# A change to a kernel

A Trainium2 kernel in Tile. Each change is traced through the code before it is run; then its result is given, and at the end why.

## The inputs

From the reference program:

~~~python
D_MODEL = 2048
BATCH = 1
SEQ = 256
DEPTH = 1
DEC_BATCH = 8
DEC_SEQ = 8
PAST_LEN = 2048
PAGE_SIZE = 128
GLA_HEADS = 4
GLA_DK = D_MODEL // 2 // GLA_HEADS
GLA_DV = D_MODEL // GLA_HEADS
GLA_GATE_RANK = 16
GLA_GATE_TAU = 16.0
GLA_CHUNK = 64
SSD_INNER = 2 * D_MODEL
SSD_HEAD_DIM = 64
SSD_HEADS = SSD_INNER // SSD_HEAD_DIM
SSD_GROUPS = 8
SSD_HPG = SSD_HEADS // SSD_GROUPS
SSD_STATE = 128
SSD_CONV = 4
SSD_CONV_DIM = SSD_INNER + 2 * SSD_GROUPS * SSD_STATE
SSD_CHUNK = 64
D_FF = ((8 * D_MODEL // 3 + 255) // 256) * 256
N_ADA = 6
EPS = 1e-6
SPLIT_SIZES = (GLA_HEADS * GLA_DK, GLA_HEADS * GLA_DK, GLA_HEADS * GLA_DV, GLA_HEADS * GLA_DV,
               GLA_GATE_RANK, SSD_INNER, SSD_CONV_DIM, SSD_HEADS, 2 * D_MODEL)
N_IN = sum(SPLIT_SIZES)
kernel_name = "hybrid_gla_ssd_adaln_decoder_step"
_first_inputs = setup_inputs
_narrow_inputs = setup_inputs
~~~

The reference program's inputs, by name, type and shape:

~~~text
x_prompt: float32 [1, 256, 2048]
x_sample: float32 [8, 8, 2048]
c_prompt: float32 [1, 2048]
c_sample: float32 [8, 2048]
state_gla: float32 [1, 8, 4, 256, 512]
state_ssm: float32 [1, 8, 64, 64, 128]
state_conv: float32 [1, 8, 3, 6144]
w_ada: float32 [1, 2048, 12288]
b_ada: float32 [1, 12288]
w_in: float32 [1, 2048, 20560]
w_gla_gate: float32 [1, 16, 1024]
b_gla_gate: float32 [1, 1024]
gla_norm: float32 [1, 512]
w_gla_proj: float32 [1, 2048, 2048]
conv_w: float32 [1, 4, 6144]
conv_b: float32 [1, 6144]
dt_bias: float32 [1, 64]
A_log: float32 [1, 64]
d_skip: float32 [1, 64]
ssd_norm: float32 [1, 4096]
w_ssd_proj: float32 [1, 4096, 2048]
w_mix_out: float32 [1, 2048, 2048]
w_ffn_in: float32 [1, 2048, 11264]
w_ffn_out: float32 [1, 5632, 2048]
final_norm: float32 [2048]
~~~

## The kernel

This version passes the check below. Parts that the changes do not touch are left out, as marked.

~~~python
from contextlib import ExitStack
import numpy as np
import concourse.bass as bass
import concourse.bacc as bacc
import concourse.tile as tile
from concourse import mybir
from concourse.bass_utils import run_bass_kernel_spmd
F32 = mybir.dt.float32
F32R = mybir.dt.float32r
I32 = mybir.dt.int32
AF = mybir.ActivationFunctionType
ALU = mybir.AluOpType
PSUM = bass.MemoryType.PSUM
DRAM = bass.MemoryType.DRAM
D = 2048
NT = 320
NP = 256
NS = 64
KT = 16
EPS = 1e-6
GH = 4
NG = 8
FFC = (8, 8, 6)
ADA_ORDER = [1, 5, 2, 6, 3, 7] + list(range(8, 24))
NQ = 21
N_S = 10
N_ST = 10
N_N = 5
GATE_Q = 1
FLUSH = 2
SPARE = (8, 16)
AHEAD0 = 4
AHEAD = 4
NORM_SLOTS = (2, 5)
S_AHEAD = 2
GLA_ORDER = ("i5", "i7", "p0", "i6", "i8", "p1", "i10", "i9", "p2", "i11")
C_MASK = 0
C_SEL = 448
C_ROW = 512
C_N = 516
E_ONES = 0
E_IDENT = 128
E_BA = 256
E_N = 352
V_GN = 0
V_SN = 4
V_FN = 36
V_DS = 52
V_CB = 84
V_CW = 132
V_N = 324
def hybrid_kernel(tc, ctx, a, o):
    nc = tc.nc
    V, S, G = nc.vector, nc.scalar, nc.gpsimd
    const = ctx.enter_context(tc.tile_pool(name="const", bufs=1))
    stage = ctx.enter_context(tc.tile_pool(name="stage", bufs=2))
    pool = ctx.enter_context(tc.tile_pool(name="pool", bufs=1))
    psum = ctx.enter_context(tc.tile_pool(name="psum", bufs=1, space=PSUM))
    dram = ctx.enter_context(tc.tile_pool(name="dram", bufs=1, space=DRAM))
    ctx.enter_context(tc.manual_schedule(engines={mybir.EngineType.PE}))
    def qtile(dt=F32, name="q"):
        t = pool.tile([128, 4, NT], dt, tag="q", bufs=NQ, name=name)
        return t
    def stile(shape, dt=F32, name="s"):
        t = pool.tile(shape, dt, tag="s", bufs=N_S, name=name)
        return t
    def ntile(shape, dt=F32, name="n"):
        t = pool.tile(shape, dt, tag="n", bufs=N_N, name=name)
        return t
    def mm_ps():
        t = psum.tile([128, 512], F32, tag="mm", bufs=4, name="mm")
        return t
    def ax_ps(name="ax"):
        t = psum.tile([128, 512], F32, tag="ax", bufs=3, name=name)
        return t
    erl = const.tile([128, E_N], F32)
    cst = const.tile([128, C_N], F32)
    vec = const.tile([128, V_N], F32)
# ... lines 79 to 82 left out
    eps_t = const.tile([128, 1], F32)
    one_t = const.tile([128, 1], F32)
    mod = const.tile([128, 96, 9], F32)
    V.memset(eps_t, EPS)
    V.memset(one_t, 1.0)
    def tt(eng, out, in0, in1, op):
        return eng.tensor_tensor(out=out, in0=in0, in1=in1, op=op)
    def act(out, in_, func, **kw):
        return S.activation(out=out, in_=in_, func=func, **kw)
    class Tensor:
        last = None
        def matmul(self, *args, **kw):
            Tensor.last = nc.tensor.matmul(*args, **kw)
        def transpose(self, *args, **kw):
            Tensor.last = nc.tensor.transpose(*args, **kw)
    T = Tensor()
    def now(x):
        if Tensor.last is not None:
            after(x, Tensor.last)
        return x
    def after(x, y):
        tc.add_manual_dep(x.ins, y.ins.name, mybir.DependencyInfo(mybir.DependencyClass.NoSync, mybir.DependencyReason.DATA),
                          reason="take the buffer no earlier than its data")
    def split(hi, lo, src, eng=V):
        first = S.copy(hi, src)
        return first, tt(eng, lo, src, hi.bitcast(F32), ALU.subtract)
    class Background:
        def __init__(self):
            self.queue = []
            self.wait = 0
        def add(self, gen):
            self.queue.append(gen)
        def tick(self):
            if self.wait > 0:
                self.wait -= 1
                return
            if self.queue:
                try:
                    self.wait = next(self.queue[0]) or 0
                except StopIteration:
                    self.queue.pop(0)
        def drain(self):
            while self.queue:
                self.wait = 0
                self.tick()
    bg = Background()
    def load_raw(src, spare=False):
        if spare:
            raw = pool.tile([128, 1024], F32, tag="q", bufs=NQ, name="araw")
        else:
            raw = stage.tile([128, 1024], F32, tag="raw", bufs=4, name="raw")
        load = nc.sync.dma_start(raw, src)
        if spare:
            now(load)
        return raw
    def split_w(raw):
        whi = stage.tile([128, 1024], F32R, tag="whi", bufs=3, name="whi")
        wlo = stage.tile([128, 1024], F32R, tag="wlo", bufs=3, name="wlo")
        return (whi, wlo), split(whi, wlo, raw)
    class Stream:
        def __init__(self, plan):
            self.plan = plan
            self.raws = []
            self.parts = []
            self.used = 0
            self.hold = []
        def fetch(self, n):
            while len(self.raws) < min(self.used + n, len(self.plan)):
                name, i, q, h = self.plan[len(self.raws)]
                self.raws.append(load_raw(a[name][i, q, :, h * 1024:(h + 1) * 1024]))
        def ahead(self, n):
            self.fetch(n)
            while len(self.parts) < min(self.used + n, len(self.plan)):
                i = len(self.parts)
                part, ops = split_w(self.raws[i])
                self.parts.append(part)
                hold = self.hold.pop(0) if self.hold else None
                for x, y in zip(ops, hold or ()):
                    after(x, y)
        def take(self, name):
            assert self.plan[self.used] == name, (self.plan[self.used], name)
            self.ahead(1)
            self.used += 1
            return self.parts[self.used - 1]
    STAGES = ((0, (0,)), (0, (1,)), (1, (0, 1)), (2, (0, 1)), (3, (0, 1)))
    COLS = (1, 2, 4, 3, 0)
    def win(i):
        return [("w_in", i, q) for q in range(4)]
    def plan():
        p = []
        for w in GLA_ORDER:
            p += win(int(w[1:])) if w[0] == "i" else [("w_gp", int(w[1:]), n) for n in range(4)]
        for g in range(NG):
            base = 12 + 5 * (g // 2)
            if g % 2 == 0:
                p += win(base)
            p += win(base + 1 + 2 * (g % 2))
            p += win(base + 2 + 2 * (g % 2))
            p += [("w_gp", 3, n) for n in range(4)] if g == 0 else [("w_sp", g - 1, n) for n in range(4)]
        for c in range(4):
            p += win(32 + c)
            if c == 0:
                p += [("w_sp", NG - 1, n) for n in range(4)]
            p += win(36 + c)
        p += [("w_mix", n, q) for n in range(4) for q in range(4)]
        c0 = 0
        for nch in FFC:
            p += [("w_fi", c0 + c, q) for c in range(nch) for q in range(4)]
            p += [("w_fo", n, c0 // 2 + q) for n in range(4) for q in range(nch // 2)]
            c0 += nch
        return [("w_in", ci, q, h) for q, halves in STAGES for ci in COLS for h in halves] + [
            w + (h,) for w in p for h in range(2)]
    stream = Stream(plan())
    c_s = const.tile([128, KT, 32], F32)
    V.memset(c_s, 0.0)
    c_raw = stile([128, KT, 9], name="c_raw")
    nc.sync.dma_start(c_raw, a["cT"])
    act(c_s[:, :, 0:9], c_raw, AF.Silu)
    class Ada:
        def __init__(self):
            self.units = []
            for h in range(2):
                for c in (0, 4):
                    self.units += [(a["w_adf"][c // 4, h, u], c, 2 * h, 2, u) for u in range(2)]
            for j, c in enumerate(ADA_ORDER):
                self.units += [(a["w_ada"][j, q], c, 0, 4, q) for q in range(4)]
            self.loaded = []
            self.parts = []
            self.ps = None
            self.hold = None
        def load(self, small=False, spare=False):
            if self.units:
                src, c, b0, nb, q = self.units.pop(0)
                if small:
                    raws = []
                    for h in range(4):
                        raw = stile([128, 512], name="araw")
                        now(nc.sync.dma_start(raw, src[:, h * 512:(h + 1) * 512]))
                        raws.append(raw)
                else:
                    raws = [load_raw(src[:, h * 1024:(h + 1) * 1024], spare or c < 8) for h in range(2)]
                self.loaded.append((c, b0, nb, q, raws))
        def mm(self):
            self.flush()
            if not self.loaded:
                return
            c, b0, nb, q, raws = self.loaded.pop(0)
            if q == 0:
                t = psum.tile([128, 512], F32, tag="ad", bufs=1, name="ad")
# ... lines 232 to 235 left out
            for j in range(m):
                T.matmul(self.ps[32 * (j % 4):32 * (j % 4) + 32, :w], c_s[:, m * q + j, :],
                         raws[j // n][:, (j % n) * w:(j % n) * w + w], start=q == 0 and j < 4,
                         stop=q == nb - 1 and j >= m - 4, tile_position=(0, 32 * (j % 4)))
            if q == nb - 1:
                part = stile([128, 512], name="adap")
                S.copy(part[:, :w], self.ps[:, :w])
                self.parts.append((c, b0, nb, part))
        def flush(self):
            while self.parts:
# ... lines 246 to 252 left out
                src = pool.tile([128, nb, 9], F32, tag="ada", bufs=1, name="strips")
                V.tensor_reduce(out=src, in_=p2[:, 0:128 * nb].rearrange("p (a j m) -> p a m j", j=4, m=32)[:, :, 0:9],
                                axis=mybir.AxisListType.X, op=ALU.add)
                if c // 4 in (1, 4):
                    x = V.scalar_tensor_tensor(out=dst, in0=src, scalar=1.0, in1=bias, op0=ALU.add, op1=ALU.add)
                else:
                    x = tt(V, dst, src, bias, ALU.add)
                if self.hold:
                    after(x, self.hold)
                    self.hold = None
                if c // 4 == 2:
                    V.tensor_scalar(out=dst, in0=dst, scalar1=0.5, scalar2=None, op0=ALU.mult)
        def busy(self):
            return bool(self.units or self.loaded)
    ada = Ada()
    def block(ps, wh, wl, xh, xl, start, stop):
        T.matmul(ps, wh, xh, start=start, stop=False)
        T.matmul(ps, wh, xl, start=False, stop=False)
        T.matmul(ps, wl, xh, start=False, stop=stop)
    def quad_mm(pss, name, xq, first, last, evac, n_ada, apart, later):
# ... lines 273 to 275 left out
        for h in range(2):
            wh, wl = stream.take(name + (h,))
            for mb in range(4):
                for k2 in range(2):
                    kk = 2 * h + k2
                    c = k2 * 512 + mb * 128
                    block(pss[mb][:, :NT], wh[:, c:c + 128], wl[:, c:c + 128],
                          xh[:, kk], xl[:, kk], first and kk == 0, last and kk == 3)
                if mb == 0:
                    stream.ahead(1 if apart and last and h == 1 else S_AHEAD)
                if h == 0 and mb == 1 and later is not None:
                    later()
                if last and h == 1 and evac is not None:
                    evac(mb, pss)
                bg.tick()
        if n_ada:
            ada.mm()
    quad_no = [0]
    ada_every = [0]
    def gemm(names, quads, evac, apart=False):
        pss = [mm_ps() for _ in range(4)]
        n = len(names)
        for q in range(n):
            quad_no[0] += 1
            xq = quads(q) if callable(quads) else quads[q]
            quad_mm(pss, names[q], xq, q == 0, q == n - 1, evac,
                    1 if ada_every[0] and len(ada.units) > 4 and quad_no[0] % ada_every[0] == 0 else 0, apart,
                    (lambda: quads(q + 1)) if callable(quads) and q + 1 < n else None)
    def rstd_from(accs, n):
        ps = ax_ps("sum")
        for i, acc in enumerate(accs):
            T.matmul(ps[:, :NT], ones, acc, start=i == 0, stop=i == len(accs) - 1)
        r = ntile([128, NT], name="rstd")
        act(r, ps[:, :NT], AF.Sqrt, scale=1.0 / n, bias=eps_t)
        V.reciprocal(r, r)
        return r
    TOK = ((0, 0), (128, 0), (192, 64))
    def rstd_sums(ps, accs):
        for tb, (t0, _) in enumerate(TOK):
            for i, acc in enumerate(accs):
                T.matmul(ps[:, tb:tb + 1], acc[:, t0:t0 + 128], ones[:, 0:1], start=i == 0, stop=i == len(accs) - 1)
    def rstd_rows(ps, n):
        v = const.tile([128, 3], F32, name="v")
        act(v, ps[:, 0:3], AF.Sqrt, scale=1.0 / n, bias=eps_t)
        V.reciprocal(v, v)
        for tb, (t0, skip) in enumerate(TOK):
            T.matmul(ps[:, 64 + t0 + skip:192 + t0], v[:, tb:tb + 1].to_broadcast([128, 128]), ident[:, skip:],
                     start=True, stop=True)
        return ps[:, 64:64 + NT]
    def sqrt_table(x):
        after(S.preload_act_table_set("sqrt_and_others"), x)
    def sq_acc(acc, src, first, eng):
        if first:
            act(acc, src, AF.Square)
        else:
            s = ntile([128, NT], name="sq")
            act(s, src, AF.Square)
            tt(eng, acc, acc, s, ALU.add)
    def bc_seq(blk):
        return mod[:, blk, 1:9].unsqueeze(2).to_broadcast([128, 8, 8])
    def seqs(t):
        return t[:, NP:NT].rearrange("p (b t) -> p b t", t=8)
    def modulate(f, hi, lo, k, b_sc, b_sh):
        act(f[:, :NP], f[:, :NP], AF.Identity, scale=mod[:, b_sc + k, 0:1], bias=mod[:, b_sh + k, 0:1])
        fs = seqs(f)
        tt(V, fs, fs, bc_seq(b_sc + k), ALU.mult)
        tt(V, fs, fs, bc_seq(b_sh + k), ALU.add)
        return split(hi[:, k], lo[:, k], f)
    dt_tok = const.tile([128, 3, 64], F32)
    cs_tok = const.tile([128, 3, 64], F32)
    nd_tok = const.tile([128, 64], F32)
    dL_tok = const.tile([128, 2, 64], F32)
    dtL_tok = const.tile([64, 64], F32)
    xs_tok = const.tile([128, 512], F32)
    ws = const.tile([128, 8, 64], F32)
    w_pad = [xs_tok, ws]
    ecs_r = const.tile([128, 64], F32)
    ecs_all = const.tile([128, 64, 8], F32)
    cs_d = dram.tile([64, NT], F32)
    def ssd_prep(xd):
        c2 = stile([64, 448], name="cst2")
        now(nc.sync.dma_start(c2, a["cst2"]))
        ee = ntile([64, NT], name="ee")
        act(ee, xd, AF.Abs)
        act(ee, ee, AF.Exp, scale=-1.0)
        eA = const.tile([64, 1], F32)
        now(act(eA, dtv[:, 1:2], AF.Exp))
        zz = ntile([64, NT], name="zz")
        V.tensor_scalar(out=zz, in0=ee, scalar1=2.0, scalar2=None, op0=ALU.add)
        V.reciprocal(zz, zz)
        tt(V, zz, ee, zz, ALU.mult)
        z2 = ee
        tt(V, z2, zz, zz, ALU.mult)
        pp = ntile([64, NT], name="pp")
        V.tensor_scalar(out=pp, in0=z2, scalar1=1.0 / 15, scalar2=1.0 / 13, op0=ALU.mult, op1=ALU.add)
        for d in (11, 9, 7, 5, 3, 1):
            tt(V, pp, pp, z2, ALU.mult)
            V.tensor_scalar(out=pp, in0=pp, scalar1=1.0 / d, scalar2=None, op0=ALU.add)
        V.scalar_tensor_tensor(out=pp, in0=pp, scalar=2.0, in1=zz, op0=ALU.mult, op1=ALU.mult)
        dt = xd
        V.scalar_tensor_tensor(out=dt, in0=xd, scalar=0.0, in1=pp, op0=ALU.max, op1=ALU.add)
        dA = ee
        V.tensor_scalar(out=dA, in0=dt, scalar1=eA, scalar2=-1.0, op0=ALU.mult, op1=ALU.mult)
        cs = zz
        V.tensor_tensor_scan(out=cs, data0=c2[:, 0:NT], data1=dA, initial=0.0, op0=ALU.mult, op1=ALU.add)
        nc.sync.dma_start(cs_d, cs)
        nd = pp
        csp = cs[:, :NP].rearrange("p (c t) -> p c t", t=128)
        css = seqs(cs)
        tt(V, nd[:, :NP].rearrange("p (c t) -> p c t", t=128), csp,
           csp[:, :, 127:128].to_broadcast([64, 2, 128]), ALU.subtract)
        tt(V, seqs(nd), css, css[:, :, 7:8].to_broadcast([64, 8, 8]), ALU.subtract)
        dL = ee
        act(dL[:, 0:128], nd[:, 0:128], AF.Exp, scale=-1.0, bias=cs[:, 255:256])
        act(dL[:, 128:], nd[:, 128:], AF.Exp, scale=-1.0)
        dtL = ntile([64, 64], name="dtL")
        tt(V, dtL, dt[:, NP:], dL[:, NP:], ALU.mult)
        last = stile([64, 64, 8], name="last")
        tt(G, last, css[:, :, 7].unsqueeze(1).to_broadcast([64, 64, 8]),
           ident[0:64, 0:64].unsqueeze(2).to_broadcast([64, 64, 8]), ALU.mult)
        yield 24
        ps = ax_ps("prep")
        for tb in range(3):
            w = 128 if tb < 2 else 64
            T.transpose(ps[:w, 64 * tb:64 * tb + 64], dt[:, 128 * tb:128 * tb + w], ident[:64, :64])
            T.transpose(ps[:w, 192 + 64 * tb:256 + 64 * tb], cs[:, 128 * tb:128 * tb + w], ident[:64, :64])
        V.tensor_copy(dt_tok[:, 0:2].rearrange("p a b -> p (a b)"), ps[:, 0:128])
        V.tensor_copy(dt_tok[0:64, 2], ps[0:64, 128:192])
        V.tensor_copy(cs_tok[:, 0:2].rearrange("p a b -> p (a b)"), ps[:, 192:320])
        V.tensor_copy(cs_tok[0:64, 2], ps[0:64, 320:384])
        yield 4
        ps = ax_ps("prep")
        T.transpose(ps[:, 0:64], nd[:, 0:128], ident[:64, :64])
        for tb in range(2):
            T.transpose(ps[:, 64 + 64 * tb:128 + 64 * tb], dL[:, 128 * tb:128 * tb + 128], ident[:64, :64])
        T.transpose(ps[0:64, 192:256], dtL, ident[:64, :64])
        T.matmul(ps[:, 320:384], c2[:, 320:448], cs_tok[0:64, 2], start=True, stop=True)
        V.tensor_copy(nd_tok, ps[:, 0:64])
# ... lines 414 to 420 left out
    def stack_stationary(R):
        hs = stile([96, 4, 128], F32R, name="hs")
        tt(G, hs, R.bitcast(F32).unsqueeze(1).to_broadcast([96, 4, 128]),
           row.unsqueeze(2).to_broadcast([96, 4, 128]), ALU.mult)
        return hs
    def quarter(i):
        return slice(32 * i, 32 * i + 32)
    def stack_v(x, hf):
        m = stile([96, 512], F32R, name="mv")
        src = x[quarter(hf)]
        S.copy(m[quarter(hf)], src)
        S.copy(m[quarter(2)], src)
        tt(V, m[quarter(1 - hf)], src, m[quarter(hf)].bitcast(F32), ALU.subtract)
        return m
    def stack_k(ps, hf, n):
        R = pool.tile([96, n, 128], F32R, tag="k", bufs=3, name="R")
        src = ps[quarter(hf), 0:128 * n].rearrange("p (a b) -> p a b", a=n)
        S.copy(R[quarter(0)], src)
        S.copy(R[quarter(1)], src)
        tt(V, R[quarter(2)], src, R[quarter(hf)].bitcast(F32), ALU.subtract)
        return [stack_stationary(R[:, i]) for i in range(n)]
    ya = [None] * 4
    yb = [None] * 4
    class GlaHead:
        r = None
    heads = [GlaHead() for _ in range(4)]
    def gla_gate(H, hd):
        gw = pool.tile([128, 256], F32, tag="k", bufs=3, name="gw")
        nc.sync.dma_start(gw[64:81], a["wg"][hd])
        d64 = ntile([128, NT], name="d64")
        now(nc.sync.dma_start(d64, a["d64"]))
        t3 = qtile(name="ge")
        H.eb, H.enb = eb, enb = t3[:, 0:2], t3[:, 2:4]
        t4 = qtile(name="gd")
        H.ed, H.qe = ed, _ = t4[:, 0:2], t4[:, 2:4]
        for kb in range(2):
            ps = ax_ps("gate")
            T.matmul(ps[:, :NT], gw[64:81, kb * 128:kb * 128 + 128], glr[64:81], start=True, stop=True)
            ab = ntile([128, NT], name="ab")
            mn = ntile([128, NT], name="mn")
            first = act(ab, ps[:, :NT], AF.Abs)
            if kb == 0:
                table = S.preload_act_table_set("natural_log_exp_and_others")
                after(table, first)
            V.tensor_scalar(out=mn, in0=ps[:, :NT], scalar1=0.0, scalar2=None, op0=ALU.min)
            after(act(ab, ab, AF.Exp, scale=-1.0), table)
            act(ab, ab, AF.Ln, bias=one_t)
# ... lines 468 to 479 left out
    def gla_begin(hd, apart=False):
        H = heads[hd]
        H.hd = hd
        H.gate = gla_gate(H, hd)
        next(H.gate)
        if not apart:
            next(H.gate)
        H.KK = []
        for kb in range(2):
            kkt = pool.tile([128, 1280], F32, tag="q", bufs=NQ, name="KK")
            now(G.memset(kkt[:, 64:128], 0.0))
            now(G.memset(kkt[:, 704:768], 0.0))
            H.KK.append(kkt)
        H.qpad = stile([128, 2, 8, 32], name="qpad")
        now(G.memset(H.qpad, 0.0))
        H.kx = stile([128, 2, 128], name="kx")
        H.kes = H.kx[:, :, 64:128]
        return H
    def gla_qk(H, mb, pss):
        kb = mb % 2
        ps = pss[mb]
        if mb < 2:
            qe, qpad = H.qe, H.qpad
            V.scalar_tensor_tensor(out=qe[:, kb], in0=ps[:, :NT], scalar=1.0 / 16, in1=H.eb[:, kb],
                                   op0=ALU.mult, op1=ALU.mult)
            for hf in range(2):
                G.tensor_copy(qpad[:, kb, 4 * hf:4 * hf + 4, 8 * hf:8 * hf + 8],
                              qe[:, kb, NP + 32 * hf:NP + 32 * hf + 32].rearrange("p (b t) -> p b t", t=8))
            return
        kk, ed, enb = H.KK[kb], H.ed, H.enb
        p4 = ps[:, :NP].rearrange("p (c t) -> p c t", t=64)
        ke = bass.AP(tensor=kk.tensor, offset=kk.offset, ap=[list(kk.ap[0]), [320, 4], [1, 64]])
        kd = bass.AP(tensor=kk.tensor, offset=kk.offset + 256, ap=[list(kk.ap[0]), [320, 4], [1, 64]])
        tt(V, kd, p4, ed[:, kb, :NP].rearrange("p (c t) -> p c t", t=64), ALU.mult)
        tt(V, ke, p4, enb[:, kb, :NP].rearrange("p (c t) -> p c t", t=64), ALU.mult)
        tt(V, H.kes[:, kb], ps[:, NP:NT], enb[:, kb, NP:], ALU.mult)
        tt(V, H.kx[:, kb, 0:64], ps[:, NP:NT], ed[:, kb, NP:], ALU.mult)
        for i in (1, 2, 3):
            G.tensor_scalar(out=kk[:, 256 * (i + 1):256 * (i + 1) + 64 * i],
                            in0=kk[:, 256 * i:256 * i + 64 * i],
                            scalar1=H.eb[:, kb, 64 * i + 63:64 * i + 64], scalar2=None, op0=ALU.mult)
    class States:
        def __init__(self, srcs, dsts):
            self.srcs, self.dsts = srcs, dsts
            self.tiles = []
            self.stored = 0
        def load(self, n):
            while len(self.tiles) < min(len(self.srcs), n):
                st = pool.tile([128, 512], F32, tag="st", bufs=N_ST, name="st")
                now(nc.sync.dma_start(st, self.srcs[len(self.tiles)]))
                self.tiles.append(st)
        def read(self, ps, stationary, n, start, stop):
            self.load(4 * n + 8)
            for j in range(4):
                T.matmul(ps[32 * j:32 * j + 32, :], stationary[j], self.tiles[4 * n + j],
                         start=start, stop=stop, tile_position=(0, 32 * j))
        def update(self, n, j, k, v, apply):
            i = 4 * n + j
            ps = ax_ps("upd")
            T.matmul(ps, k, v, start=True, stop=True)
            apply(self.tiles[i], ps)
            self.store(i - 1)
        def store(self, n):
            while self.stored < n:
                now(nc.sync.dma_start(self.dsts[self.stored], self.tiles[self.stored]))
                self.stored += 1
    def gla_work(H):
        hd, vT, KK, qe, kx = H.hd, H.vT, H.KK, H.qe, H.kx
        order = [(4 * hf + j, kb) for hf in range(2) for kb in range(2) for j in range(4)]
        states = States([a["S_gla"][hd, b, kb] for b, kb in order], [o["gla_s"][hd, b, kb] for b, kb in order])
        yield 6 if hd else 12
        states.load(4)
        yield 4
        psK = ax_ps("kT")
        for kb in range(2):
            T.transpose(psK[0:64, 128 * kb:128 * kb + 128], kx[:, kb, 0:64], ident)
        ps = ax_ps("vT")
        for mb in range(4):
            T.transpose(ps[0:64, 128 * mb:128 * mb + 128], vT[:, mb, NP:], ident)
        S.copy(xs_tok[0:64], ps[0:64])
        hst = [stack_k(psK, hf, 2) for hf in range(2)]
        yield 4
        psA = ax_ps("inter")
        for n in range(4):
            hf, kb = divmod(n, 2)
            if kb == 0:
                mv = stack_v(xs_tok, hf)
            states.read(psA, [H.qpad[:, kb, 4 * hf + j] for j in range(4)], n, n == 0, n == 3)
            yield 1
            for j in range(4):
                tok = NP + 8 * (4 * hf + j) + 7
                def decay(st, ps, kb=kb, tok=tok):
                    V.scalar_tensor_tensor(out=st, in0=st, scalar=H.eb[:, kb, tok:tok + 1], in1=ps,
                                           op0=ALU.mult, op1=ALU.add)
                states.update(n, j, hst[hf][kb][:, j], mv, decay)
                yield 1
        inter = stile([128, 512], name="inter")
        S.copy(inter, psA)
        yield 1
        states.store(16)
        vt = []
        for tb in range(2):
            ps = ax_ps("vT")
            for mb in range(4):
                T.transpose(ps[:, 128 * mb:128 * mb + 128], vT[:, mb, 128 * tb:128 * tb + 128], ident)
            v = stile([128, 512], name="vtok")
            S.copy(v, ps)
            vt.append(v)
            yield
        att = stile([128, 448], name="att")
        now(G.memset(att, 0.0))
        ps = ax_ps("att")
# ... lines 592 to 604 left out
        yield
        k4 = stile([128, 2, 256], name="k4")
        for sb in range(2):
            ps = ax_ps("k4")
# ... lines 609 to 612 left out
        oT = qtile(name="oT")
        ss = ntile([128, NT], name="ss")
        for mb in range(4):
            c = slice(128 * mb, 128 * mb + 128)
# ... lines 617 to 624 left out
        yield 4
        while H.r is None:
            yield
        rs = rstd_from([ss], 512)
        H.hi = qtile(F32R, name="ohi")
        H.lo = qtile(F32R, name="olo")
        for mb in range(4):
# ... lines 632 to 635 left out
        for kb in range(2):
            ps = ax_ps("fin")
            for sb in range(2):
                T.matmul(ps, k4[:, sb, 128 * kb:128 * kb + 128], vt[sb], start=sb == 0, stop=sb == 1)
                yield
            fs = stile([128, 512], name="fs")
            S.copy(fs, ps)
            nc.sync.dma_start(o["gla_p"][hd, kb], fs)
    def accumulate(acc_q, mb, ps, first):
        dst = acc_q[:, mb]
        if first:
            S.copy(dst, ps[:, :NT])
        else:
            tt(V, dst, dst, ps[:, :NT], ALU.add)
    def project(w, g, hl, acc_q, first, name):
        for n in range(4):
            if first:
                yt = qtile(name=name)
                acc_q[n] = yt
            gemm([(w, g, n)], [hl], lambda mb, pss, n=n: accumulate(acc_q[n], mb, pss[mb], first))
    def gla_proj(H):
        project("w_gp", H.hd, (H.hi, H.lo), ya, H.hd == 0, "ya")
    nc.sync.dma_start(erl, a["erl"])
    xq = []
# ... lines 660 to 663 left out
    for _ in range(4):
        ada.load()
    acc = ntile([128, NT], name="ss")
    for k in range(KT):
        sq_acc(acc, xq[k // 4][:, k % 4], k == 0, V)
    r1 = rstd_from([acc], D)
    def normed(q, h):
        part = xq[q][:, 2 * h:2 * h + 2]
        return tt(V, part, part, r1.unsqueeze(1).to_broadcast([128, 2, NT]), ALU.mult)
# ... lines 673 to 678 left out
    dtv = const.tile([64, 2], F32)
    now(nc.sync.dma_start(dtv, a["dtv"]))
    hq = []
    def next_h(q, ks):
        if q == len(hq):
            hi = qtile(F32R, name="hh")
            lo = qtile(F32R, name="hl")
            hq.append((hi, lo))
        hi, lo = hq[q]
        for k in ks:
            ops = modulate(xq[q][:, k], hi, lo, k, 16 + 4 * q, 4 * q)
        return ops
    stream.fetch(4)
    for _ in range(AHEAD0):
        ada.load()
    cols = {ci: qtile(name="col") for ci in COLS}
    for t in w_pad:
        G.memset(t, 0.0)
    glr = const.tile([128, NT], F32)
    V.memset(glr[64:96], 1.0)
    stream.hold = [None, next_h(0, (0, 1))]
    for si, (q, halves) in enumerate(STAGES):
        hi, lo = hq[q]
        n_units = 4 if si == 0 else 8 if si < 4 else 0
        slots = 4 * len(COLS) * len(halves)
        spare = SPARE[len(halves) - 1]
        slot = 0
        done = 0
        if si < 4:
            nq, nh = STAGES[si + 1]
        if si == 4:
            m_ps = ax_ps("misc")
            for i in range(KT):
                block(m_ps[0:80, :NT], mhi[:, 80 * i:80 * i + 80], mlo[:, 80 * i:80 * i + 80],
                      hq[i // 4][0][:, i % 4], hq[i // 4][1][:, i % 4], i == 0, i == KT - 1)
            V.tensor_copy(glr[64:80], m_ps[64:80, :NT])
            xd = glr[0:64]
            V.tensor_scalar(out=xd, in0=m_ps[0:64, :NT], scalar1=dtv[:, 0:1], scalar2=None, op0=ALU.add)
        for ci in COLS:
            dst = cols[ci]
            stream.fetch(len(halves) + 4)
            if si == 4 and ci == 2:
                gla_begin(0)
            pss = [mm_ps() for _ in range(4)]
            for n, h in enumerate(halves):
                wh, wl = stream.take(("w_in", ci, q, h))
                for mb in range(4):
                    for k2 in range(2):
                        kk = 2 * h + k2
                        c = k2 * 512 + mb * 128
                        block(pss[mb][:, :NT], wh[:, c:c + 128], wl[:, c:c + 128], hi[:, kk], lo[:, kk],
                              n == 0 and k2 == 0, n == len(halves) - 1 and k2 == 1)
                    if n == len(halves) - 1:
                        if mb == 0:
                            stream.ahead(2)
                        accumulate(dst, mb, pss[mb], si == 0)
                    slot += 1
                    if si < 4 and slot in NORM_SLOTS[:len(nh)]:
                        now(normed(nq, nh[NORM_SLOTS.index(slot)]))
                    if len(ada.units) > 64 and len(ada.loaded) < AHEAD:
                        ada.load()
                    if done < n_units and (done + 1) * (slots - spare) <= slot * n_units:
                        ada.mm()
                        done += 1
                    elif si < 4 and slot == slots - spare + FLUSH:
                        ada.flush()
                        next_h(nq, [2 * h + k for h in nh for k in range(2)])
                        if si == 3:
                            mraw = qtile(name="mraw").rearrange("p a b -> p (a b)")
                            now(nc.sync.dma_start(mraw, a["w_misc"]))
                            mhi = qtile(F32R, name="mhi").rearrange("p a b -> p (a b)")
                            mlo = qtile(F32R, name="mlo").rearrange("p a b -> p (a b)")
                            split(mhi, mlo, mraw)
    r0, vT0, qk1, vT1 = cols[2], cols[1], cols[3], cols[4]
    qk0 = [cols[0][:, i] for i in range(4)]
    H = heads[0]
    for mb in range(4):
        gla_qk(H, mb, qk0)
    H.vT = vT0
    H = gla_begin(1)
    H.vT = vT1
    for mb in range(4):
        gla_qk(H, mb, [qk1[:, i] for i in range(4)])
    for mb in range(4):
        act(r0[:, mb], r0[:, mb], AF.Silu)
    heads[0].r = r0
    bg.add(gla_work(heads[0]))
    def gla_qk_gemm(hd):
        H = gla_begin(hd, True)
        def quads(q):
            if q == GATE_Q:
                next(H.gate, None)
            return hq[q]
        gemm(win(3 * hd), quads, lambda mb, pss: gla_qk(H, mb, pss))
    def gla_v_gemm(hd):
        H = heads[hd]
        H.vT = qtile(name="vT")
        gemm(win(3 * hd + 1), hq, lambda mb, pss: S.copy(H.vT[:, mb], pss[mb][:, :NT]))
    def gla_r_gemm(hd):
        H = heads[hd]
        r = qtile(name="r")
        def evac(mb, pss):
            act(r[:, mb], pss[mb][:, :NT], AF.Silu)
            if mb == 3:
                H.r = r
        gemm(win(3 * hd + 2), hq, evac)
    def gla_next(hd):
        bg.drain()
        bg.add(gla_work(heads[hd]))
        gla_proj(heads[hd - 1])
    gla_r_gemm(1)
    gla_v_gemm(2)
    gla_next(1)
    bg.add(ssd_prep(xd))
    gla_qk_gemm(2)
    gla_r_gemm(2)
    gla_next(2)
    gla_v_gemm(3)
    gla_qk_gemm(3)
    gla_next(3)
    gla_r_gemm(3)
    prev = heads[3]
    ada_every[0] = 2
    def conv_evac(ck, dst, cvs, cvo):
        def f(mb, pss):
            ps = pss[mb]
            u = stile([128, 352], name="u")
            us = u[:, 259:347].rearrange("p (b t) -> p b t", t=11)
            first = S.copy(u[:, 3:259], ps[:, :NP])
            after(G.memset(u[:, 0:3], 0.0), first)
            after(G.tensor_copy(us[:, :, 0:3], cvs[:, mb].rearrange("p (b t) -> p b t", t=3)), first)
            S.copy(us[:, :, 3:11], seqs(ps))
            G.tensor_copy(cvo[:, mb, 0:3], u[:, 256:259])
            G.tensor_copy(cvo[:, mb, 3:27].rearrange("p (b t) -> p b t", t=3), us[:, :, 8:11])
            i = 4 * ck + mb
            cw = V_CW + 4 * i
            av = ntile([128, 352], name="cacc")
            V.tensor_scalar(out=av[:, 0:344], in0=u[:, 0:344], scalar1=vec[:, cw:cw + 1],
                            scalar2=vec[:, V_CB + i:V_CB + i + 1], op0=ALU.mult, op1=ALU.add)
            for k in (1, 2, 3):
                V.scalar_tensor_tensor(out=av[:, 0:344], in0=u[:, k:k + 344], scalar=vec[:, cw + k:cw + k + 1],
                                       in1=av[:, 0:344], op0=ALU.mult, op1=ALU.add)
            act(dst[:, mb, :NP], av[:, 0:256], AF.Silu)
            act(seqs(dst[:, mb]), av[:, 259:347].rearrange("p (b t) -> p b t", t=11)[:, :, 0:8], AF.Silu)
            if mb == 3:
                nc.sync.dma_start(o["conv_o"][ck], cvo)
        return f
    def conv_gemm(ck, wi, name):
        cvs = pool.tile([128, 4, 24], F32, tag="cvs", bufs=1, name="cvs")
        now(nc.sync.dma_start(cvs, a["conv_s"][ck]))
        cvo = pool.tile([128, 4, 27], F32, tag="cvo", bufs=1, name="cvo")
        dst = qtile(name=name)
        gemm(win(wi), hq, conv_evac(ck, dst, cvs, cvo))
        return dst
    def bc8(x):
        return x.unsqueeze(2).to_broadcast([x.shape[0], 8, 64])
    def v8(x):
        return x.rearrange("p (h d) -> p h d", d=64)
    class SsdGroup:
        pass
    def ssd_work(W):
# ... lines 840 to 844 left out
        cpad = pool.tile([128, 8, 32], F32, tag="k", bufs=3, name="cpad")
# ... lines 846 to 855 left out
        for mb in range(4):
            T.transpose(ps[0:64, 128 * mb:128 * mb + 128], xs[:, mb, NP:], ident)
        xl = stile([64, 512], name="xl")
        tt(V, v8(xl), v8(ps[0:64]), bc8(dtL_tok[:, hsl]), ALU.mult)
        tt(V, v8(xs_tok[0:64]), v8(ps[0:64]), bc8(dt_tok[0:64, 2, hsl]), ALU.mult)
        yield 4
        psA = ax_ps("inter")
        for hf in range(2):
# ... lines 864 to 877 left out
            for j in range(4):
                states.update(hf, j, hst[hf][:, j], mv, lambda st, ps: tt(V, st, st, ps, ALU.add))
                yield 1
        inter = stile([128, 512], name="inter")
        tt(V, v8(inter), v8(psA), bc8(ecs_r[:, hsl]), ALU.mult)
        yield 1
# ... lines 884 to 887 left out
        T.matmul(ps[0:64, 384:448], Bc[:, 256:320], Cc[:, 256:320], start=True, stop=True)
        cb = stile([128, 448], name="cb")
        tt(V, cb[:, 0:384], ps[:, 0:384], mask[:, 0:384], ALU.mult)
        tt(V, cb[0:64, 384:448], ps[0:64, 384:448], mask[0:64, 384:448], ALU.mult)
        wt = ws[0:64]
        for i in range(2):
            now(tt(V, wt[:, 4 * i:4 * i + 4], csb[i][0:64, :, NP:],
                   cs_tok[0:64, 2, 8 * g + 4 * i:8 * g + 4 * i + 4].unsqueeze(2).to_broadcast([64, 4, 64]),
                   ALU.subtract))
        V.tensor_scalar(out=wt, in0=wt, scalar1=0.0, scalar2=None, op0=ALU.min)
        act(wt, wt, AF.Exp)
        tt(V, wt, wt, cb[0:64, 384:448].unsqueeze(1).to_broadcast([64, 8, 64]), ALU.mult)
        yield
        xdt = []
        for tb in range(2):
            ps = ax_ps("xT")
            for mb in range(4):
                T.transpose(ps[:, 128 * mb:128 * mb + 128], xs[:, mb, 128 * tb:128 * tb + 128], ident)
            xt = stile([128, 512], name="xdt")
            tt(V, v8(xt), v8(ps), bc8(dt_tok[:, tb, hsl]), ALU.mult)
            xdt.append(xt)
            yield
        ps = ax_ps("bT")
        for tb in range(2):
            T.transpose(ps[:, 128 * tb:128 * tb + 128], Bc[:, 128 * tb:128 * tb + 128], ident)
        bt = stile([128, 2, 128], name="bt")
        S.copy(bt, ps[:, 0:256].rearrange("p (a b) -> p a b", a=2))
        xL = []
        for tb in range(2):
            xl = stile([128, 512], name="xL")
            tt(G, v8(xl), v8(xdt[tb]), bc8(dL_tok[:, tb, hsl]), ALU.mult)
            xL.append(xl)
        yield 3
        ps = ax_ps("fin")
        for tb in range(2):
            T.matmul(ps, bt[:, tb], xL[tb], start=tb == 0, stop=tb == 1)
            yield
        fs = stile([128, 512], name="fs")
        S.copy(fs, ps)
        nc.sync.dma_start(o["ssm_p"][g], fs)
        def weights(h):
            cbr = csb[h // 4][:, h % 4]
            hh = 8 * g + h
            w = pool.tile([128, 384], F32, tag="w", bufs=4, name="w")
            now(act(w[:, 0:128], cbr[:, 0:128], AF.Relu, scale=-1.0, bias=cs_tok[:, 0, hh:hh + 1]))
            now(act(w[:, 128:256], cbr[:, 128:256], AF.Relu, scale=-1.0, bias=nd_tok[:, hh:hh + 1]))
            now(act(w[:, 256:384], cbr[:, 128:256], AF.Relu, scale=-1.0, bias=cs_tok[:, 1, hh:hh + 1]))
            act(w, w, AF.Exp, scale=-1.0)
            tt(G, w, w, cb[:, 0:384], ALU.mult)
            return w
        ahead = [weights(0), weights(1)]
        yield 4
        for j in range(4):
# ... lines 941 to 943 left out
            w = [ahead.pop(0), ahead.pop(0)]
            for cols, lhs, rhs, first in (
                    (slice(0, 256), xdt[0], lambda e: w[e][:, 0:256], True),
                    (slice(128, 256), xdt[1], lambda e: w[e][:, 256:384], False),
                    (slice(256, 320), xs_tok, lambda e: ws[:, 2 * j + e], True),
                    (slice(256, 320), inter, lambda e: sel, False)):
                for e in range(2):
                    h = 2 * j + e
                    T.matmul(ps[64 * e:64 * e + 64, cols], lhs[:, 64 * h:64 * h + 64], rhs(e), start=first,
                             stop=not first, tile_position=(0, 64 * e))
            i = 4 * g + j
            V.scalar_tensor_tensor(out=xs[:, j], in0=xs[:, j], scalar=vec[:, V_DS + i:V_DS + i + 1],
                                   in1=ps[:, :NT], op0=ALU.mult, op1=ALU.add)
            yield 4
    def ssd_finish(W):
        g, xs = W.g, W.xs
        while not W.zdone:
            yield
        ss = ntile([128, NT], name="ss")
        for j in range(4):
            tt(V if j == 3 else G, xs[:, j], xs[:, j], W.z[:, j], ALU.mult)
            sq_acc(ss, xs[:, j], j == 0, V)
        yield 8
# ... lines 967 to 975 left out
    def ssd_proj(W):
        project("w_sp", W.g, (W.hi, W.lo), yb, W.g == 0, "yb")
    ya_d = dram.tile([4, 128, 4, NT], F32)
    bcm = None
    wprev = None
    for g in range(NG):
        gp, gi = g // 2, g % 2
        if gi == 0:
            bcm = conv_gemm(3 * gp, 12 + 5 * gp, "bcm")
        W = SsdGroup()
        W.g, W.bcm = g, bcm
        W.xs = conv_gemm(3 * gp + 1 + gi, 12 + 5 * gp + 1 + 2 * gi, "xs")
        W.zdone = False
        bg.drain()
        bg.add(ssd_work(W))
        bg.add(ssd_finish(W))
        W.z = qtile(name="z")
        def evac_z(mb, pss):
            act(W.z[:, mb], pss[mb][:, :NT], AF.Silu)
            W.zdone = mb == 3
        gemm(win(12 + 5 * gp + 2 + 2 * gi), hq, evac_z)
        if g == 0:
            gla_proj(prev)
            for n in range(4):
                nc.sync.dma_start(ya_d[n], ya[n])
        else:
            ssd_proj(wprev)
        wprev = W
    mq = []
    for c in range(4):
        m = qtile(name="m")
        now(nc.sync.dma_start(m, ya_d[c]))
        def evac_a(mb, pss, m=m):
            t = ntile([128, NT], name="th")
            act(t, pss[mb][:, :NT], AF.Tanh, scale=0.5)
            V.scalar_tensor_tensor(out=m[:, mb], in0=t, scalar=1.0, in1=m[:, mb], op0=ALU.add, op1=ALU.mult)
        gemm(win(32 + c), hq, evac_a)
        if c == 0:
            bg.drain()
            ssd_proj(wprev)
        hi = qtile(F32R, name="mhi")
        lo = qtile(F32R, name="mlo")
        def evac_b(mb, pss, m=m, c=c, hi=hi, lo=lo):
            t = ntile([128, NT], name="th")
            act(t, pss[mb][:, :NT], AF.Tanh, scale=0.5)
            V.scalar_tensor_tensor(out=yb[c][:, mb], in0=t, scalar=1.0, in1=yb[c][:, mb],
                                   op0=ALU.add, op1=ALU.mult)
            tt(V, m[:, mb], m[:, mb], yb[c][:, mb], ALU.add)
            split(hi[:, mb], lo[:, mb], m[:, mb])
        gemm(win(36 + c), hq, evac_b)
        mq.append((hi, lo))
    def residual(dst, ps, blk):
        V.scalar_tensor_tensor(out=dst[:, :NP], in0=ps[:, :NP], scalar=mod[:, blk, 0:1], in1=dst[:, :NP],
                               op0=ALU.mult, op1=ALU.add)
        t = pool.tile([128, 8, 8], F32, tag="rs", bufs=2, name="rt")
        tt(V, t, seqs(ps), bc_seq(blk), ALU.mult)
        return tt(V, seqs(dst), seqs(dst), t, ALU.add)
    def last_apart(accs, src, i):
        if i < KT - 1:
            sq_acc(accs[0], src, i == 0, G if i == 12 else V)
            return None
        sq = ntile([128, NT], name="sq")
        accs.append(sq)
        return act(sq, src, AF.Square)
    x1, xf = [], []
    def scale2(f, k, n=3):
        act(f[:, k, :NP], x1[n][:, k, :NP], AF.Identity, scale=mod[:, 64 + 4 * n + k, 0:1])
        tt(V, seqs(f[:, k]), seqs(x1[n][:, k]), bc_seq(64 + 4 * n + k), ALU.mult)
    acc2 = ntile([128, NT], name="ss")
    accs2 = [acc2]
    for n in range(4):
# ... lines 1047 to 1051 left out
        def evac_m(mb, pss, x=x, n=n, f=f):
            done = residual(x[:, mb], pss[mb], 32 + 4 * n + mb)
            sq = last_apart(accs2, x[:, mb], 4 * n + mb)
            if n == 3:
                if mb == 0:
                    sqrt_table(done)
                if mb == 3:
                    stream.hold = [(sq, done)]
                return
            scale2(f, mb, n)
# ... lines 1062 to 1073 left out
    def ada_end():
        yield 2
        ada.flush()
    bg.add(ada_end())
    h2 = []
    def next_h2(q):
        if q == len(h2):
# ... lines 1081 to 1083 left out
            for k in range(4):
# ... lines 1085 to 1094 left out
                tt(V, lo[:, k, NP:], f[:, k, NP:], hi[:, k, NP:].bitcast(F32), ALU.subtract)
                if q == 0 and k == 1:
                    stream.hold = [(x, y)]
            h2.append((hi, lo))
        return h2[q]
    acc3 = ntile([128, NT], name="ss")
    accs3 = [acc3]
    c0 = 0
    for pi, nch in enumerate(FFC):
# ... lines 1104 to 1108 left out
        for c in range(nch):
            def evac_f(mb, pss, c=c):
                if mb < 2:
                    return
                i = 2 * c + mb - 2
                hi, lo = aq[i // 4]
                t = ntile([128, NT], name="sg")
                act(t, pss[mb - 2][:, :NT], AF.Silu)
                tt(V, t, t, pss[mb][:, :NT], ALU.mult)
                split(hi[:, i % 4], lo[:, i % 4], t)
            gemm([("w_fi", c0 + c, q) for q in range(4)], next_h2, evac_f)
        for n in range(4):
            def evac_o(mb, pss, n=n, pi=pi):
                x = x1[n][:, mb]
                done = residual(x, pss[mb], 80 + 4 * n + mb)
                if pi == len(FFC) - 1 and n == 3 and mb == 0:
                    sqrt_table(done)
                if pi == len(FFC) - 1:
                    last_apart(accs3, x, 4 * n + mb)
                    S.mul(x, x, vec[:, V_FN + 4 * n + mb:V_FN + 4 * n + mb + 1])
# ... lines 1129 to 1138 left out
def _pack(w):
    k, n = w.shape
    return np.ascontiguousarray(
        w.reshape(k // 512, 4, 128, n // 512, 512).transpose(3, 0, 2, 1, 4)).reshape(n // 512, k // 512, 128, 2048)
def _cols(v):
    return np.ascontiguousarray(v.reshape(-1, 128).T)
def _constants():
    c = np.zeros((128, C_N), np.float32)
    c2 = np.zeros((64, 448), np.float32)
    s = np.arange(128)[:, None]
    t = np.arange(256)[None, :]
    c[:, C_MASK:C_MASK + 256] = s <= t
    c[:, C_MASK + 256:C_MASK + 384] = s + 128 <= t[:, 128:]
    q = np.arange(64)
    c[:64, C_MASK + 384:C_MASK + 448] = (q[:, None] <= q[None, :]) & (q[:, None] // 8 == q[None, :] // 8)
    r = np.arange(128)
    for tok in range(64):
# ... lines 1156 to 1168 left out
def _conv_blocks():
    order = []
    for gp in range(4):
        g0, g1 = 2 * gp, 2 * gp + 1
        order += [32 + g0, 40 + g0, 32 + g1, 40 + g1]
        order += [4 * g0 + i for i in range(4)] + [4 * g1 + i for i in range(4)]
    return np.array(order)
def kernel(**inputs):
# ... lines 1177 to 1200 left out
    arr["w_misc"] = np.ascontiguousarray(wm.reshape(16, 128, 80).transpose(1, 0, 2)).reshape(128, 1280)
    cols = []
    for h in range(4):
        cols += [w[:, oq + 256 * h:oq + 256 * h + 256], w[:, ok + 256 * h:ok + 256 * h + 256],
                 w[:, ov + 512 * h:ov + 512 * h + 512], w[:, orr + 512 * h:orr + 512 * h + 512]]
    for gp in range(4):
# ... lines 1207 to 1230 left out
    a = {k: nc.dram_tensor(k, v.shape, mybir.dt.from_np(v.dtype), kind="ExternalInput").ap()
         for k, v in arr.items()}
    o = {k: nc.dram_tensor(k, s, F32, kind="ExternalOutput").ap() for k, s in outs.items()}
# ... lines 1234 to 1254 left out
~~~

## The check

Each version is built for the chip and then run in the instruction-level simulator with its race detector on. The run must end, and the outputs must be finite and agree with the reference within bounds. A version can fail by a data race, a semaphore race, a deadlock, NaN or inf, wrong values, a read of memory that it has not written, or a refusal by the build. The simulator fills memory that was never written with NaN and refuses most reads of bytes that still belong to an earlier tile. Tile gives a tile its slot at its first write; tiles of one tag take their slots in the order in which the code first writes them, while other ready work may be reordered; a deadlock over slots is found when the kernel is built.

## Change 1, to the kernel above

~~~diff
--- before.py
+++ after.py
@@ -121,8 +121,8 @@
                     self.wait = next(self.queue[0]) or 0
                 except StopIteration:
                     self.queue.pop(0)
-        def drain(self):
-            while self.queue:
+        def drain(self, keep=None):
+            while self.queue and self.queue[0] is not keep:
                 self.wait = 0
                 self.tick()
     bg = Background()
@@ -165,7 +165,7 @@
             self.used += 1
             return self.parts[self.used - 1]
     STAGES = ((0, (0,)), (0, (1,)), (1, (0, 1)), (2, (0, 1)), (3, (0, 1)))
-    COLS = (1, 2, 4, 3, 0)
+    COLS = (0, 1, 2, 3, 4)
     def win(i):
         return [("w_in", i, q) for q in range(4)]
     def plan():
@@ -547,7 +547,7 @@
         hd, vT, KK, qe, kx = H.hd, H.vT, H.KK, H.qe, H.kx
         order = [(4 * hf + j, kb) for hf in range(2) for kb in range(2) for j in range(4)]
         states = States([a["S_gla"][hd, b, kb] for b, kb in order], [o["gla_s"][hd, b, kb] for b, kb in order])
-        yield 6 if hd else 12
+        yield 6
         states.load(4)
         yield 4
         psK = ax_ps("kT")
@@ -697,6 +697,17 @@
     glr = const.tile([128, NT], F32)
     V.memset(glr[64:96], 1.0)
     stream.hold = [None, next_h(0, (0, 1))]
+    def first_head(ci, mb):
+        H = heads[0]
+        if ci == 0:
+            gla_qk(H, mb, [cols[0][:, i] for i in range(4)])
+        elif ci == 1 and mb == 3:
+            H.vT = cols[1]
+            bg.add(gla_work(H))
+        elif ci == 2:
+            act(cols[2][:, mb], cols[2][:, mb], AF.Silu)
+            if mb == 3:
+                H.r = cols[2]
     for si, (q, halves) in enumerate(STAGES):
         hi, lo = hq[q]
         n_units = 4 if si == 0 else 8 if si < 4 else 0
@@ -717,7 +728,7 @@
         for ci in COLS:
             dst = cols[ci]
             stream.fetch(len(halves) + 4)
-            if si == 4 and ci == 2:
+            if si == 4 and ci == 0:
                 gla_begin(0)
             pss = [mm_ps() for _ in range(4)]
             for n, h in enumerate(halves):
@@ -732,7 +743,11 @@
                         if mb == 0:
                             stream.ahead(2)
                         accumulate(dst, mb, pss[mb], si == 0)
+                        if si == 4:
+                            first_head(ci, mb)
                     slot += 1
+                    if si == 4:
+                        bg.tick()
                     if si < 4 and slot in NORM_SLOTS[:len(nh)]:
                         now(normed(nq, nh[NORM_SLOTS.index(slot)]))
                     if len(ada.units) > 64 and len(ada.loaded) < AHEAD:
@@ -749,20 +764,13 @@
                             mhi = qtile(F32R, name="mhi").rearrange("p a b -> p (a b)")
                             mlo = qtile(F32R, name="mlo").rearrange("p a b -> p (a b)")
                             split(mhi, mlo, mraw)
-    r0, vT0, qk1, vT1 = cols[2], cols[1], cols[3], cols[4]
-    qk0 = [cols[0][:, i] for i in range(4)]
-    H = heads[0]
-    for mb in range(4):
-        gla_qk(H, mb, qk0)
-    H.vT = vT0
+    qk1, vT1 = cols[3], cols[4]
+    prep = ssd_prep(xd)
+    bg.add(prep)
     H = gla_begin(1)
     H.vT = vT1
     for mb in range(4):
         gla_qk(H, mb, [qk1[:, i] for i in range(4)])
-    for mb in range(4):
-        act(r0[:, mb], r0[:, mb], AF.Silu)
-    heads[0].r = r0
-    bg.add(gla_work(heads[0]))
     def gla_qk_gemm(hd):
         H = gla_begin(hd, True)
         def quads(q):
@@ -783,13 +791,12 @@
                 H.r = r
         gemm(win(3 * hd + 2), hq, evac)
     def gla_next(hd):
-        bg.drain()
+        bg.drain(prep if hd == 1 else None)
         bg.add(gla_work(heads[hd]))
         gla_proj(heads[hd - 1])
     gla_r_gemm(1)
     gla_v_gemm(2)
     gla_next(1)
-    bg.add(ssd_prep(xd))
     gla_qk_gemm(2)
     gla_r_gemm(2)
     gla_next(2)
~~~

### Trace

**1. The diff, hunk by hunk.**
- `drain(self, keep=None)` stops when the head of the queue is `keep`.
- `COLS` becomes `(0, 1, 2, 3, 4)`, which alters the weight order and the first writes of `cols` (tag "q").
- `yield 6` replaces 12 for head 0.
- `first_head` issues `gla_qk`, `gla_work(heads[0])` and the r Silu inside stage 4.
- `gla_begin(0)` moves to `ci == 0`.
- `bg.tick()` runs on each stage-4 slot.
- `ssd_prep` is queued before `gla_begin(1)`, and the old head-0 block goes.
- `gla_next(1)` drains only up to `prep`, and the later `bg.add(ssd_prep(xd))` goes.

**2. Does the weight stream still match?** Both `plan()` and the stage loop iterate `COLS`, so `take(("w_in", ci, q, h))` meets the same tuple. The host index is still `ci`. Closed by the assert in `take`.

**3. Are head 0's inputs written in time?** `glr[64:80]`, the gate's input, is copied from `m_ps` before the `ci` loop, so `gla_begin(0)` at `ci == 0` finds it. `gla_qk(H, mb, ...)` follows `accumulate(dst, mb, ...)` of the same column. `H.vT` is set before `bg.add`, and the generator unpacks `H.vT` only at its first `next`. `H.r` is set after the fourth Silu, and the work waits in `while H.r is None`. Tile orders these reads by access. Operands and engines are those of the removed block. Closed.

**4. Tags "s", "k", "ax" around `gla_begin(1)`.** Head 0's work now stands part-way through its state loop. "s" holds qpad0, kx0, four hs and one mv (7), and qpad1 and kx1 make 9 of `N_S = 10`. The second mv makes 10, with mv0 finished by then. "ax" has 3 banks: psA holds one, and gate and upd tiles turn over in the other two. Tag "k" needs one gw while both R tiles end with the hs products. No block.

**5. Ticks of head 0's work.** Stage 4 has 5 x 8 = 40 slots. The work is added in slot 16 and ticked there, so it gets slots 16 to 40, which is 25 ticks. `gla_r_gemm(1)` and `gla_v_gemm(2)` give 32 each, so 89 ticks precede `gla_next(1)`. A `yield k` costs k + 1 ticks. Its trips: 1 (`yield 6`), 8 (`states.load(4)`), 13 (psK, vT), 18 (first `states.read`). Twenty `yield 1` follow, from 18 to 56. Then 58 is inter, 60 and 61 are the vt transposes, and 62 is att. The printed remainder (att, k4, oT, `yield 4`, four fin yields) puts the end no earlier than about 73; unseen yields only make it later.

**6. When does `ssd_prep` run now?** It starts near tick 74 or later, or in `gla_proj(0)` if the work had to be drained. `yield 24` and `yield 4` put its third part 30 ticks after its start, at tick 104 or later: at least tick 15 of `gla_proj(0)`, whose four gemms give 32. `drain(prep)` leaves it at the head, and `gla_work(heads[1])` queues behind it. So work(1) first runs at about tick 16 of `gla_proj(0)` at the earliest. Before the change it ran from tick 1, ahead of `ssd_prep`.

**7. Tag "n" under that overlap.** `ssd_prep` holds ee, zz, pp and dtL, 4 of `N_N = 5`, zz to its second part and the others to its third. That falls by tick 31 of `gla_proj(0)` even if it starts at tick 1, before `gla_begin(2)` asks for d64, ab and mn. The v and proj evacuations use no "n" tile. It closes, narrowly.

**8. Tag "q" at `gla_qk_gemm(2)`, 21 slots.** Live on entry, with head 0 finished and projected:
- hq, eight;
- vT1 (`cols[4]`), one;
- head 1's ge, gd and two KK, four;
- r1 and vT2, two;
- ya, four.

That is 19. `gla_begin(2, True)` wants ge, gd and two KK, so 23. Two slots must come from head 1. vT1 is read by the vt transposes, at tick 61 of work(1). `H.eb`, in ge, is read by every `decay`, to tick 56. KK and qe are unpacked in `gla_work` and have no printed use; the part-hidden code that could read them stands after the vt loop. r1 waits for the finish.

**9. Did the old order reach those releases?** Yes. work(1) then had 32 ticks in `gla_proj(0)` and 32 in `gla_qk_gemm(2)`. The vt transposes at 61 and att at 62 were issued before the next gemm needed the last banks. The count of 23 therefore agrees with `NQ = 21` in the passing version.

**10. And the new order?** From the start of `gla_proj(0)`, `gla_qk_gemm(2)` ends at tick 64. work(1) has then had at most about 49 ticks and is still in its state loop, short of 58 and 61. Head 2 gets two of its four tiles; whichever pair comes second has no slot. If KK is second, `gla_qk` with mb = 2 cannot write `kd` and `ke`, so it never reads `pss[2]`. If ge and gd are second, mb = 0 already stops.

**11. Can TensorE go past this?** "mm" has `bufs=4`, all held by `gla_qk_gemm(2)`. `gla_r_gemm(2)` takes four more. Its `pss[2]` matmul (or `pss[0]`) needs a bank that the blocked `gla_qk` has not read. PE is under `manual_schedule`, so it keeps code order. work(1)'s tick 61 is placed about ten or more ticks later, behind that matmul. The matmul waits for the evacuation, the evacuation for a "q" slot, the slot for head 1's last `decay` or vT1's transposes, and those for the matmul. `GATE_Q` only places the gate in the second quad and frees nothing.

**12. Remaining place.** `glr[0:64]` is overwritten in place by `dt = xd`, while the gates read `glr[64:81]`. The rows are disjoint. No fault there.

**13. Weighing.** Values, first writes and the smaller tags hold. Putting `ssd_prep` ahead of work(1) moves head 1's "q" releases behind the gemm that needs them, on any schedule that keeps PE order. The doubt lies in the hidden lines of `gla_work` and `gla_gate`, which settle the exact last uses of KK and qe. The forecast is a slot deadlock found at the build.

Verdict before the run: it deadlocks (chance of passing: 17 in 100).

### Result

The version deadlocked.

~~~text
DeadlockException: Deadlock detected!
Tile KK_3387 (needed by I-3388, InstMemset from kernel.py::490) is waiting for a slot of tag 'q' of pool 'pool' (bufs=21); all of that tag's slots are held by KK_2294, KK_2297, col_254, gd_2262, gd_3370, ge_2261, ge_3369, hh_1158, hh_1592, hh_259, hh_772, hl_1159, hl_1593, hl_260, hl_773, r_2323, vT_2652, ya_3057, ya_3126, ya_3206, ya_3288.
Tile whi_3834 (needed by I-3836, InstTensorCopy from kernel.py::107) is waiting for a slot of tag 'whi' (without tag= or offset=, a tile's tag is its name) of pool 'stage' (bufs=3); all of that tag's slots are held by whi_3683, whi_3733, whi_3796.
Tile mm_3786 (needed by I-3810, InstMatmult from kernel.py::95) is waiting for a slot of tag 'mm' (without tag= or offset=, a tile's tag is its name) of pool 'psum' (bufs=4); all of that tag's slots are held by mm_3398, mm_3399, mm_3784, mm_3785.
Tile raw_4009 (needed by I-4010, InstDMACopy from kernel.py::134) is waiting for a slot of tag 'raw' (without tag= or offset=, a tile's tag is its name) of pool 'stage' (bufs=4); all of that tag's slots are held by raw_3832, raw_3870, raw_3908, raw_3944.
If the tiles on a line above must be live at the same time, raise bufs= for their tag or give some of them another tag.
  line 1241, in kernel: with tile.TileContext(nc) as tc:
~~~

## Trying a fix

Steps 8 to 11 found it: KK_3387 is head 2's KK, col_254 vT1, ge_2261 and KK_2294 head 1's; mm_3786 is `pss[2]` of `gla_r_gemm(2)`. `bg.drain(prep if hd == 1 else None)` delays work(1); finishing `prep` there restores its 64 ticks while keeping `ssd_prep` early.

~~~diff
--- before.py
+++ after.py
@@ -792,5 +792,5 @@
         gemm(win(3 * hd + 2), hq, evac)
     def gla_next(hd):
-        bg.drain(prep if hd == 1 else None)
+        bg.drain()
         bg.add(gla_work(heads[hd]))
         gla_proj(heads[hd - 1])
~~~

With the queue empty, `gla_work(heads[1])` again gets 32 ticks in `gla_proj(0)` and 32 in `gla_qk_gemm(2)`, so vT1's transposes at tick 61 precede the blocked bank, as in the passing version. `ssd_prep` then finishes with four of five "n" slots, before `gla_begin(2)`; its transposes need no later matmul. The remaining risk is a fault in the stage-4 overlap that the build's stop concealed. Chance of passing: 86 in 100.

The patched version passed the check.

The run confirms that draining the whole queue at `gla_next(1)` clears the deadlock, and that the stage-4 overlap hides no second fault from the check; the patched version was not run on a chip. The patch cures the fault. It gives up letting `ssd_prep` spread into `gla_proj(0)`: `drain` sets `self.wait = 0`, so its waits are skipped there. The `keep` argument is left unused.

## Why change 1 failed

The rule comes from the code: `Background` ticks only `self.queue[0]`, so a generator left at the head delays every release of the work behind it, while TensorE under `manual_schedule` keeps code order. Before the change, `gla_next(1)` emptied the queue before adding work(1), and `ssd_prep` was added only after `gla_proj(0)`, so it stood behind work(1).

On a chip. The build stops while the instructions are being ordered, so no program exists and nothing reaches a chip.

On a chip. The build stops while the instructions are being ordered, so no program exists and nothing reaches a chip.

The trace in hindsight. The forecast was right. Steps 8 to 11 decided it.

Slips of one tick: step 5's "no earlier than about 73" is 72 by the printed yields. Step 6's "tick 74", "tick 104", "tick 15" and "tick 16" are then at the earliest 73, 103, 14 and 15. Step 10's "at most about 49 ticks" is 50, still short of 58 and 61.

Step 11 was wrong that `GATE_Q` places the gate in the second quad: `later()` calls `quads(1)` already in the first quad, at `h == 0 and mb == 1`, so `next(H.gate, None)` first runs there. By the message no slot of tag "q" came free from that either, so the forecast stands.

Step 10 left open which pair of head 2 came second; the result settles KK. The doubt in step 13 about the last uses of KK rested on left-out lines; both of head 1's KK tiles were still held. The patched version passed with work(1) again ticking from the start of `gla_proj(0)`, which bears out step 9.

To carry over. When a change reorders or delays background generators that share a queue, recount the ticks at which each one's last read releases slots of a full tag, and compare that with the first in-order TensorE instruction that waits for the next slot, directly or, as here, through a bank whose evacuation needs that slot. This rests on the code, the message and the run of the patched version.
